# Gated convolution and linear-recurrence block with gated feed-forward, 512 tokens

A Trainium2 kernel in Tile, and a series of changes to it. Each change is traced through the code, then its result is given.

The kernel normalises 512 token rows, projects them, runs a gated depthwise convolution and a gated linear recurrence side by side, mixes them and ends with a feed-forward layer. For the large products each fp32 operand is split into a high and a low F32R part, and a tile product is the sum of three matmuls in a PSUM bank. Weights arrive in chunks: `load_chunk` brings a raw tile by DMA, `emit_to` splits it into a pair, and `weights` hands the pair out. The opening part stands under `tc.manual_schedule`, where transposes on the tensor engine turn the rows `xt` into the columns `h1p`, and the early matmuls fill banks `z`. Semaphores follow from the tracked reads and writes of each tile, taken in the order of the code.

## The inputs

The reference program's inputs, by name, type and shape:

~~~text
x: float32 [1, 512, 1024]
norm1_g: float32 [1, 1024]
w_in: float32 [1, 1024, 6656]
b_in: float32 [1, 6656]
conv_dw_w: float32 [1, 31, 1024]
conv_dw_b: float32 [1, 1024]
conv_ln_g: float32 [1, 1024]
conv_ln_b: float32 [1, 1024]
conv_w_out: float32 [1, 1024, 1024]
conv_b_out: float32 [1, 1024]
lru_conv_w: float32 [1, 4, 1280]
lru_conv_b: float32 [1, 1280]
lru_wa: float32 [1, 16, 80, 80]
lru_ba: float32 [1, 1280]
lru_wx: float32 [1, 16, 80, 80]
lru_bx: float32 [1, 1280]
lru_lambda: float32 [1, 1280]
lru_w_out: float32 [1, 1280, 1024]
w_mix_out: float32 [1, 1024, 1024]
norm2_g: float32 [1, 1024]
ffn_w1: float32 [1, 1024, 2816]
ffn_w3: float32 [1, 1024, 2816]
ffn_w2: float32 [1, 2816, 1024]
norm_f_g: float32 [1024]
~~~

## The kernel

This version passes the check below. Parts that the changes do not touch are left out, as marked.

~~~python
from contextlib import ExitStack, nullcontext
import concourse.bass as bass
import concourse.tile as tile
from concourse import mybir
from concourse.masks import make_identity
from concourse._compat import with_exitstack
F32 = mybir.dt.float32
F32R = mybir.dt.float32r
AF = mybir.ActivationFunctionType
ALU = mybir.AluOpType
P = 128
T = 512
D = 1024
DC = 1024
DR = 1280
DF = 2816
KC = 31
KL = 4
EPS = 1e-6
LRU_C = 8.0
NH, HB = 16, 80
NT = T // P
ND = D // P
NR = DR // P
NF = DF // P
SLOTS, SHORT = 63, 5
RAW = 4
HL = 5
AHEAD = 4
BEHIND = 5
WARM = 8
PACK = HB // 2
ROWS_G = HB + PACK
MEAN_LAG, LAG = 9, 7
LANE_IN, LANE_OUT, XB_LAG, STEP_ROOM, LOAD_AHEAD, GATE_LAG = 3, 0, 1, 8.3, 2, 2
PIECES = 3
OUT_PIECES = {0: "1", 1: "111", 2: "01", 3: "11", 4: "111", 5: "101", 6: "111", 7: "111", 8: "101", 9: "101", 10: "100"}
SEVEN = (1, 2, 3, 4, 5, 6, 7, 8, 9, 10)
BEGUN, BEGUN_LATER = (1, 2), (3,)
SUMS_AT, SUMS_STEP, SUMS_LAG, STORE_LAG = 3, 3, 2, 2
STORED_LAG = 3
SUMS_DENSE, SUMS_OWN, SUMS_EACH = 22, 40, (56, 68)
F_LATE, F_AT, OUT_MIX, MIX_LATE_LAG, LATE_LAG = 2, 6, 1, 2, 8
OUT_IN = 0
KEPT = {2: 1, 3: 2, 4: 3, 5: 4, 6: 5, 7: 6, 8: 7, 9: 7, 10: 7}
ROWS = [
    ("norm1_g", 8), ("b_in", 52), ("conv_dw_b", 8), ("conv_ln_g", 8), ("conv_ln_b", 8),
    ("conv_b_out", 8), ("lru_conv_b", 10),
    ("lru_lambda", 10), ("norm2_g", 8), ("lru_conv_w", 40),
    ("conv_dw_w", 248),
]
def head_rows(h):
    c0, c1, out = HB * h, HB * h + HB, []
    while c0 < c1:
        n = min(c1, P * (c0 // P + 1)) - c0
        out.append((c0 // P, c0 % P, c0 - HB * h, n))
        c0 += n
    return out
@with_exitstack
def tile_block(ctx, tc, a, out):
    nc = tc.nc
    pool = lambda name, bufs, **k: ctx.enter_context(tc.tile_pool(name=name, bufs=bufs, **k))
# ... lines 63 to 68 left out
    def tiles(tag, bufs):
        p_ = pool(tag, bufs)
        return lambda name, dtype=F32: p_.tile([P, T], dtype, tag=tag, name=name)
    longt, shortt = tiles("long", SLOTS), tiles("short", SHORT)
    def pairt(name, dtype=F32R):
        return longt(f"{name}h", dtype), longt(f"{name}l", dtype)
    def bank(name):
        return psum.tile([P, T], F32, tag="mm", name=name)
    def bank2(name):
        return psum2.tile([P, T], F32, tag="cv", name=name)
    vec, act, pe, pool_e = nc.vector, nc.scalar, nc.tensor, nc.gpsimd
    newest = {}
    put_off = []
    def sub(eng, o, x, y):
        return eng.tensor_tensor(out=o, in0=x, in1=y, op=ALU.subtract)
    def split_to(h, l, full, eng, copy=act.copy):
        copy(h, full)
        if eng is None:
            put_off.append((l, full, h.bitcast(F32)))
            return h, l
        last = sub(eng, l, full, h.bitcast(F32))
        newest["sub" if eng is pool_e else "low"] = last.ins
        return h, l
    first_steps = []
    def first_parts(h, l, full):
        def cast(cs):
            vec.tensor_copy(h[:, cs], full[:, cs])
        def low(cs):
            newest["sub"] = sub(pool_e, l[:, cs], full[:, cs], h[:, cs].bitcast(F32)).ins
        for f in (cast, low):
            first_steps.append([lambda f=f, cs=cs: f(cs) for cs in (slice(0, T), slice(T, 2 * T))])
        return h, l
    def copy_halves(h, full):
        act.copy(h[:, :T], full[:, :T])
        pool_e.tensor_copy(h[:, T:], full[:, T:])
    def lows_put_off(behind):
        while put_off:
            with tc.issue_after(behind):
                sub(vec, *put_off.pop(0))
    def split(name, full, eng, p_=None, copy=act.copy):
        p_ = p_ or pairt(name)
        return split_to(*p_, full, eng, copy)
    chunks = []
    held = {}
    emitted = [0]
    loaded_raw = {}
    def wchunk(key, src, kt, cols, where="hl", lo=pool_e, after=None):
        chunks.append((key, src, kt, cols, where, lo, after))
    def load_chunk(i):
        key, src, kt, cols = chunks[i][:4]
        raw = raws.tile([P, 1024], F32, tag="raw", name=f"raw_{key}")
        if i == 0:
            for k in range(0, kt, 4):
                nc.sync.dma_start(raw[:, k * cols : (k + 4) * cols].rearrange("p (k n) -> p k n", k=4), src[:, k : k + 4, :])
        elif callable(src):
            src(raw)
        else:
            newest["load"] = newest["any"] = nc.sync.dma_start(raw[:, : kt * cols].rearrange("p (k n) -> p k n", k=kt), src).ins
        loaded_raw[i] = raw
    def emit_chunk():
# ... lines 129 to 135 left out
        if where == "gate":
            hl = hls.tile([P, 2, 1024], F32R, tag="hl", name=f"hl_{key}")
# ... lines 138 to 140 left out
        elif where == "hl":
            hl = hls.tile([P, 2, 1024], F32R, tag="hl", name=f"hl_{key}")
            if emitted[0] == 1:
                h, l = first_parts(hl[:, 0, :n], hl[:, 1, :n], rv)
            else:
                h, l = split_to(hl[:, 0, :n], hl[:, 1, :n], rv, lo, act.copy if emitted[0] > 2 else copy_halves)
            held[key] = (h.rearrange("p (k n) -> p k n", k=kt), l.rearrange("p (k n) -> p k n", k=kt))
        else:
            held[key] = [
                split_to(longt(f"{key}h{i}", F32R), longt(f"{key}l{i}", F32R), rv[:, i * T : (i + 1) * T], lo)
                for i in range(2)
            ]
    def emit_to(n):
        while emitted[0] < min(len(chunks), n):
            emit_chunk()
    def weights(key, ahead=AHEAD):
        i = next(i for i, c in enumerate(chunks) if c[0] == key)
        emit_to(i + 1 + ahead)
        newest["at"] = i
        return held.pop(key)
    w_in = a["w_in"][0].rearrange("(k p) n -> p k n", p=P)
    def w_in_chunk(m):
        wchunk(f"in{m}", w_in[:, :, m * P : (m + 1) * P], ND, P, lo=vec if len(chunks) == 1 else pool_e)
    GLU, RX, RG, GA, GB = 0, 16, 26, 36, 44
    gate_view = lambda v: v.rearrange("p (g e m n) -> p g e m n", g=2, e=2, m=2)
    def gate_chunk(q):
        def load(raw):
            v = gate_view(raw[:, :640])
            for g, name in enumerate(("lru_wa", "lru_wx")):
                w = a[name][0, 2 * q : 2 * q + 2]
                nc.sync.dma_start(v[PACK:ROWS_G, g, :, 0, :], w.rearrange("h r c -> r h c"))
                nc.sync.dma_start(v[:PACK, g].rearrange("p e m n -> p (e m) n"), w.rearrange("h (m r) c -> r (h m) c", m=2))
        def below(rv, h):
            x, y_ = (gate_view(v)[:ROWS_G] for v in (rv, h))
            act.copy(y_[:, :, :, 0, :], x[:, :, :, 0, :])
            sub(pool_e, y_[:, :, :, 1, :], x[:, :, :, 0, :], y_[:, :, :, 0, :].bitcast(F32))
            newest["sub"] = pool_e.tensor_copy(y_[:PACK, :, :, 1, :], x[:PACK, :, :, 1, :]).ins
        wchunk(f"gate{q}", load, 1, 640, where="gate", after=below)
    ORDER = """u0 u1 rx0 rx1 gb0 rx2 u2 gb1 h0 rx3 h1 h2 u3 rx4 h3 u4 h4 gb2 h5 rx5 h6 rg0 rx6 h7 u5 rx7 h8 gb3 rg1 rg2 rx8 h9 h10 rg3 gb4 u6 h11 rx9 h12 u7 h13 gb5 rg4 rg5 rg6 ga0 gb6 h14 ga1 gb7 ga2 rg7 h15 ga3 rg8 ga4 ga5 rg9 ga6 ga7""".split()
    ORDER = [(t.rstrip("0123456789"), int(t.lstrip("abcdefghijklmnopqrstuvwxyz"))) for t in ORDER]
# ... lines 181 to 190 left out
    for j in range(8):
        for hf in range(2):
            wchunk(f"lo{j}_{hf}", lru_out[:, 5 * hf : 5 * hf + 5, j * P : (j + 1) * P], 5, P, lo=vec)
    conv_out = a["conv_w_out"][0].rearrange("(k p) n -> p k n", p=P)
    for j in [0, 4, 1, 5, 2, 6, 3, 7]:
        wchunk(f"co{j}", conv_out[:, :, j * P : (j + 1) * P], ND, P, lo=vec)
    dram = ctx.enter_context(tc.tile_pool(name="dram", bufs=1, space=bass.MemoryType.DRAM))
    IN_PLACE = ("t2", "t1", "t4", "t3")
    class Quartered:
        def __init__(self, name, w, kh, lo, parts=(), step=None, on_pool=(), put_off=()):
            self.name, self.w, self.kh = name, w, kh
            self.step = step or 1
            self.tile = lambda k, i: k + kh * i if self.step == 1 else 2 * k + i
            self.parts = {n: [None] * kh for n in parts}
            self.all_sums = [dram.tile([P, 4, T], F32, tag=f"{name}t_{k}", name=f"{name}t_{k}") for k in range(kh)]
            self.sums = {(n, k): self.all_sums[k][:, i, :] for i, n in enumerate(IN_PLACE) if n not in parts for k in range(kh)}
            self.at = {}
            def quarter(n, k):
                if n[0] == "t":
                    return self.sums[n, k]
                i, h = int(n[1]) - 1, int(n[2]) - 1
                return w[:, self.tile(k, i), h * T : (h + 1) * T]
            def chunk(key, of):
                def load(raw_t):
                    for i, q in enumerate(of):
                        nc.sync.dma_start(raw_t[:, i * T : (i + 1) * T], quarter(*q))
                for i, q in enumerate(of):
                    self.at[q] = (f"{name}{key}", i)
                wchunk(f"{name}{key}", load, len(of), T, lo=None if key in put_off else pool_e if key in on_pool else lo)
            for p_ in (("b11", "t1", "b21"), ("t2", "t3", "b22"), ("t4",)):
                p_ = [n for n in p_ if n not in parts]
# ... lines 222 to 226 left out
        def order(self):
            return [self.tile(k, i) for k in range(self.kh) for i in range(2)]
        def get(self, k, *names, ahead=AHEAD):
            out = []
            for n in names:
                if n in self.parts:
                    out.append(self.parts[n][k])
                    continue
                key, i = self.at[n, k]
                if key not in self.loaded:
                    self.loaded[key] = weights(key, ahead)
                h, l = self.loaded[key]
                out.append((h[:, i, :], l[:, i, :]))
            return out
        loaded = {}
        def make_sums(self, k):
            q = [raws.tile([P, 1024], F32, tag="raw", name=f"{self.name}ws{k}_{i}") for i in range(2)]
            for i, v in enumerate(q):
                nc.sync.dma_start(v, self.w[:, self.tile(k, i), :])
            (q11, q12), (q21, q22) = ((v[:, :T], v[:, T:]) for v in q)
            sub(vec, q22, q22, q12)
            sub(vec, q12, q12, q11)
            vec.tensor_tensor(out=q11, in0=q22, in1=q11, op=ALU.add)
# ... lines 250 to 262 left out
    KF = NF // 2
    f_sums = {k: dram.tile([P, 2, 2, 1024], F32, tag=f"fs{k}", name=f"fs{k}") for k in SEVEN}
    def f_quarter(n, k, w_, c0, c1):
        c, j = 4 * (int(n[1]) - 1), 2 * k + int(n[2]) - 1
        return w_[:, c + c0 : c + c1, j * P : (j + 1) * P]
    WHERE = {
# ... lines 269 to 271 left out
    def f_both(n, k, lo=vec):
        def load(raw_t):
            for i, w_ in enumerate((w1, w3)):
                if n[0] == "b":
                    src = f_quarter(n, k, w_, 0, 4)
                else:
                    c, e, _ = WHERE[n]
                    src = f_sums[k][:, i, int(c[1]), :].rearrange("p (k n) -> p k n", k=4)[:, :, e * P : (e + 1) * P]
                newest["any"] = nc.sync.dma_start(raw_t[:, i * T : (i + 1) * T].rearrange("p (k n) -> p k n", k=4), src).ins
        wchunk(f"f{n}_{k}", load, 8, P, lo=lo)
    def f_chunks(k, some=("b2", "t0", "t1")):
        for n in some:
            for i, w_ in enumerate((w1, w3)):
                if n == "b2":
                    src = w_[:, 4:8, 2 * k * P : 2 * (k + 1) * P]
                else:
                    src = f_sums[k][:, i, int(n[1]), :].rearrange("p (k n) -> p k n", k=4)
                wchunk(f"f{n}{i}_{k}", src, 4, 2 * P, lo=vec)
    def f_piece(k, i, c):
        quarters = (w1, w3)[i].rearrange("p (h n) c -> p n h c", n=2)[:, c, :, 2 * k * P : 2 * (k + 1) * P]
        return f"{k}_{i}_{c}", [quarters], f_sums[k][:, i].rearrange("p m (k c n) -> p c m k n", k=2, c=2)[:, c]
    def o_piece(k, c):
        four = outq.w.rearrange("p (k h) (e n) -> p h k e n", h=2, e=2)
        cs = slice(256 * c, 256 * c + 256)
        return f"o{k}_{c}", [four[:, h, k, :, cs] for h in range(2)], outq.all_sums[k][:, :, cs]
    def piece_load(name, halves, queue=nc.sync):
        raw = wsums.tile([P, 1024], F32, tag="wsum", name=f"fws{name}")
        n = 1024 // len(halves)
        for h, src in enumerate(halves):
            queue.dma_start(raw[:, h * n : h * n + n].rearrange("p (e n) -> p e n", n=256), src)
        return raw
# ... lines 303 to 312 left out
    def piece_store(raw, dest, queue=nc.sync):
        if len(dest.shape) == 4:
            dest = dest.rearrange("p m k n -> p (m k) n")
        return queue.dma_start(dest, raw.rearrange("p (m n) -> p m n", n=256))
# ... lines 317 to 337 left out
                    def stores():
                        with tc.issue_after(newest["load"]):
                            piece_store(raw, dest)
# ... lines 341 to 347 left out
    for k in BEGUN:
        for n in ("b11", "b21"):
            f_both(n, k, pool_e if (n, k) == ("b11", 2) else None if k == BEGUN[0] else vec)
    for k in BEGUN:
        f_both("t4", k, vec if k == BEGUN[0] else pool_e)
    for k in range(KF):
        if k in BEGUN + BEGUN_LATER:
# ... lines 355 to 360 left out
        else:
            for j in (2 * k, 2 * k + 1):
                wchunk(f"f1_{j}", w1[:, :, j * P : (j + 1) * P], ND, P, lo=vec if j else pool_e)
                wchunk(f"f3_{j}", w3[:, :, j * P : (j + 1) * P], ND, P, lo=vec)
            if k + 1 in SEVEN:
                for j in BEGUN_LATER:
# ... lines 367 to 369 left out
    x2_kept = [[dram.tile([P, T], F32, tag=f"x2k{t}{h}", name=f"x2k{t}{h}") for h in range(2)] for t in range(NT)]
    n_rows = sum(n for _, n in ROWS)
    n_first = ROWS[0][1]
    par = consts.tile([P, n_rows], F32, name="par")
    row_at = lambda c: (0, c) if c < n_first else (1 + (c - n_first) // P, (c - n_first) % P)
    at, col, parts = 0, {}, []
    for name, n in ROWS:
# ... lines 377 to 384 left out
        at += n
    rowt = [longt(f"rows{b}") for b in range(row_at(n_rows - 1)[0] + 1)]
    heads_b = longt("rowsh")
    pool_e.memset(heads_b[: 2 * NH, :P], 0.0)
    def load_head_rows():
        for g, name in enumerate(("lru_ba", "lru_bx")):
            nc.sync.dma_start(heads_b[g * NH : (g + 1) * NH, :HB], a[name][0].rearrange("(h p) -> h p", p=HB))
    def load_rows(i, queue=nc.sync):
        lo, m, src = parts[i]
        b, r = row_at(lo)
        queue.dma_start(rowt[b][r : r + m, :P], src)
    x_nat = a["x"].rearrange("b (t p) d -> p (b t) d", p=P)
    wide = [wsums.tile([P, 1024], F32, tag="wsum", name=f"x{t}") for t in range(PIECES)]
    xt = [[w[:, :T], w[:, T:]] for w in wide] + [[longt(f"x{t}{h}") for h in range(2)] for t in range(PIECES, NT)]
    def load_x(t):
        if t < PIECES:
            nc.sync.dma_start(wide[t], x_nat[:, t, :])
            return
        for h in range(2):
            nc.sync.dma_start(xt[t][h], x_nat[:, t, h * T : (h + 1) * T])
    eps_t = consts.tile([P, 1], F32, name="eps_t")
    vec.memset(eps_t, EPS)
    warm = consts.tile([P, 1], F32, name="warm")
    act.activation(warm, eps_t, AF.Sqrt)
    first = [i for i, (lo, _, _) in enumerate(parts) if lo < n_first]
    for i in first:
        load_rows(i, nc.scalar)
    bh = consts.tile([HB, 2 * NH], F32, name="bh")
    ident = consts.tile([P, P], F32, name="ident")
    make_identity(nc, ident)
    ones = consts.tile([P, P], F32, name="ones")
    vec.memset(ones, 1.0)
    onesr = consts.tile([P, P], F32R, name="onesr")
    act.copy(onesr, ones)
    wp = bank2("warm")
    for _ in range(WARM):
        pe.matmul(wp[:, :P], ones, ones, start=True, stop=True)
    load_x(0)
    load_x(1)
    def rows_turned(c0, c1):
        pt = bank2(f"par_ps{c0}")
        for c in range(c0, c1, P):
            m = min(P, c1 - c)
            pe.transpose(pt[:, c - c0 : c - c0 + m], rowt[row_at(c)[0]][:m, :P], ident[:m, :m])
        at = T - 2 * NH
        if c0:
            pe.transpose(pt[:, at:], heads_b[: 2 * NH, :P], ident[: 2 * NH, : 2 * NH])
        (vec.tensor_copy if c0 else act.copy)(par[:, c0:c1], pt[:, : c1 - c0])
        if c0:
            act.activation(bh, pt[:HB, at:], AF.Copy, scale=0.5)
    def pc(name, i):
        return par[:, col[name] + i : col[name] + i + 1]
    def mm3(ps, ws, xs, lo_last=False):
        n = 3 * len(ws)
        i = 0
        three = [((wh, xh), (wh, xl), (wl, xh)) for (wh, wl), (xh, xl) in zip(ws, xs)]
        if lo_last:
            three = [q[:2] for q in three] + [q[2:] for q in three]
        for l, r in (q for qs in three for q in qs):
            pe.matmul(ps, l, r, start=i == 0, stop=i == n - 1)
            i += 1
    def w_tiles(key, kt, ahead=AHEAD):
        h, l = weights(key, ahead)
        return [(h[:, k, :], l[:, k, :]) for k in range(kt)]
    stats = consts.tile([P, 3 * NT, 3], F32, name="stats")
    n_stats = [0]
    def rstd_mean(ss):
        vec.tensor_scalar(out=ss[:, 0:1], in0=ss[:, 0:1], scalar1=1.0 / D, scalar2=EPS, op0=ALU.mult, op1=ALU.add)
    def rstd_begin(half, junk, mean=True):
        i = n_stats[0]
        n_stats[0] += 1
        ss, r = stats[:, i, :2], stats[:, i, 2:3]
        act.activation(junk, half, AF.Square, accum_out=ss[:, 0:1])
        if mean:
            rstd_mean(ss)
        return ss, r
    def rstd_end(begun, half, junk, invert=True):
        ss, r = begun
        act.activation(junk, half, AF.Square, accum_out=ss[:, 1:2])
        newest["root"] = act.activation(r, ss[:, 1:2], AF.Sqrt, scale=1.0 / D, bias=ss[:, 0:1]).ins
        if invert:
            vec.reciprocal(r, r)
        return r
    def rstd_of(halves, junk, between=None):
        begun = rstd_begin(halves[0], junk[0])
        if between:
            between()
        return rstd_end(begun, halves[1], junk[1])
    def turn_half(name, rows, gname, dest, hf, bk, some):
        cs = slice(hf * 256, hf * 256 + 256)
        for c in some:
            ps = bk[c % len(bk)](f"{name}{hf}{c}")
            for t in range(2):
                src = rows[2 * hf + t][c // 4][:, (c % 4) * P : (c % 4 + 1) * P]
                pe.transpose(ps[:, t * P : (t + 1) * P], src, ident)
            g = pc(gname, c)
            h, l = (v[:, cs] for v in dest[c])
            last_h = act.activation(h, ps[:, :256], AF.Copy, scale=g)
            last = vec.scalar_tensor_tensor(out=l, in0=ps[:, :256], scalar=g, in1=h.bitcast(F32), op0=ALU.mult, op1=ALU.subtract)
        return last_h.ins, last.ins
    def spot(c, ps):
        return ((c % 4, c // 4 * 256), ((0, 1, 2, 0, 3, 4, 5, 3)[c], c in (3, 7) and 256))[len(ps) == 6]
    def turn_rows(t, ps, half=None):
        some = (range(ND), (0, 3, 1, 2, 4, 7, 5, 6))[len(ps) == 6]
        for c in some if half is None else some[4 * half : 4 * half + 4]:
            b, at = spot(c, ps)
            at += P * (t % 2)
            pe.transpose(ps[b][:, at : at + P], xt[t][c // 4][:, (c % 4) * P : (c % 4 + 1) * P], ident)
    def turned_parts(hf, ps, some=range(ND), between={}):
        cs = slice(hf * 256, hf * 256 + 256)
        for c in some:
            g = pc("norm1_g", c)
            b, at = spot(c, ps)
            p_ = ps[b][:, at : at + 256]
            h, l = (v[:, cs] for v in h1p[c])
            act.activation(h, p_, AF.Copy, scale=g)
            vec.scalar_tensor_tensor(out=l, in0=p_, scalar=g, in1=h.bitcast(F32), op0=ALU.mult, op1=ALU.subtract)
            for f in between.get(c, ()):
                f()
    def norm_sum(c):
        h, l = (v[:, HALVES[0]].bitcast(F32) for v in h1p[c])
        hn = shortt(f"hn{c}")[:, HALVES[0]]
        vec.tensor_tensor(out=hn, in0=h, in1=l, op=ALU.add)
        return hn
    def norm_scale(c, hn, by):
        vec.tensor_tensor(out=hn, in0=hn, in1=by, op=ALU.mult)
        act.copy(h1p[c][0][:, HALVES[0]], hn)
    def norm_low(c, hn):
        h, l = (v[:, HALVES[0]] for v in h1p[c])
        sub(pool_e if c % 2 else vec, l, hn, h.bitcast(F32))
    def parts_of(pair_tiles, cs=slice(0, T)):
        return [(h[:, cs], l[:, cs]) for h, l in pair_tiles]
    h1p = [pairt(f"h1{c}") for c in range(ND)]
    def half_sum(t):
        i = n_stats[0]
        n_stats[0] += 1
        ss, r = stats[:, i, :2], stats[:, i, 2:3]
        vec.tensor_tensor_reduce(out=shortt(f"n1j{t}1"), in0=xt[t][1], in1=xt[t][1], scale=1.0 / D, scalar=EPS, op0=ALU.mult, op1=ALU.add, accum_out=ss[:, 1:2])
        return ss, r
    def root(t, begun):
        ss, r = begun
        act.activation(shortt(f"n1j{t}0"), xt[t][0], AF.Square, accum_out=ss[:, 0:1])
        act.activation(r, ss[:, 0:1], AF.Sqrt, scale=1.0 / D, bias=ss[:, 1:2])
        return r
    def first_sums(t):
        return root(t, half_sum(t))
    def scale_half(t, h, r, on_act=False):
        if on_act:
            act.activation(xt[t][h], xt[t][h], AF.Copy, scale=r)
        else:
            vec.tensor_scalar(out=xt[t][h], in0=xt[t][h], scalar1=r, scalar2=None, op0=ALU.mult)
    HALVES = [slice(0, 256), slice(256, 512)]
    EARLY = 2
    EARLY_IN = [(GLU + j + 8 * o) for j in range(EARLY) for o in range(2)]
    early = []
    def early_first():
        m = EARLY_IN[0]
        early.append((m, w_tiles(f"in{m}", ND, 0), bank(f"z{m}")))
        _, ws, ps = early[0]
        order = [(0, 0), (0, 1), (0, 2), (1, 0), (0, 3), (1, 1), (0, 4), (0, 5), (2, 0), (1, 2), (2, 1), (0, 6), (2, 2), (1, 3)]
        order += [(0, 7), (2, 3), (1, 4), (1, 5), (2, 4), (2, 5), (1, 6), (2, 6), (2, 7), (1, 7)]
        xs = parts_of(h1p, HALVES[0])
        for n, (m, c) in enumerate(order):
            (wh, wl), (xh, xl) = ws[c], xs[c]
            l, r = ((wh, xh), (wh, xl), (wl, xh))[m]
            pe.matmul(ps[:, HALVES[0]], l, r, start=n == 0, stop=n == len(order) - 1)
    def early_mm(i, hf):
        m = EARLY_IN[i]
        if hf == 0:
            early.append((m, w_tiles(f"in{m}", ND, 0), bank(f"z{m}")))
        _, ws, ps = early[i]
        mm3(ps[:, HALVES[hf]], ws, parts_of(h1p, HALVES[hf]), lo_last=hf == 0)
    def early_scaled(i, by):
        z = early[i][2][:, HALVES[0]]
        vec.tensor_tensor(out=z, in0=z, in1=by, op=ALU.mult)
    def early_whole(i):
        m = EARLY_IN[i]
        early.append((m, w_tiles(f"in{m}", ND, 0), bank(f"z{m}")))
        mm3(early[i][2], early[i][1], parts_of(h1p), lo_last=True)
    ET = mybir.EngineType
    with tc.manual_schedule(engines={ET.PE, ET.Activation, ET.DVE, ET.SP, ET.Pool}):
        turned = [(bank if q < 5 else bank2)(f"tx0{q}") for q in range(6)]
        r0 = first_sums(0)
        vec.reciprocal(r0, r0)
        turn_rows(0, turned)
        rows_turned(0, n_first)
        s1 = half_sum(1)
        turn_rows(1, turned)
        emit_to(1)
        casts, lows = first_steps
        casts[0]()
        lows[0]()
        load_chunk(1)
        load_x(2)
        load_x(3)
        load_chunk(2)
        load_chunk(3)
        turned_parts(0, turned, between={0: (casts[1], lows[1])})
        early_first()
        emit_to(2)
        r1 = root(1, s1)
        r2 = half_sum(2)
        root(2, r2)
        vec.reciprocal(r2[1], r2[1])
        early_mm(1, 0)
        junk = [shortt(f"n1j3{h}") for h in range(2)]
        r3 = rstd_begin(xt[3][0], junk[0])
        for h in range(2):
            scale_half(2, h, r2[1])
        turned = [(bank2, bank)[q // 2](f"tx1{q}") for q in range(4)]
        turn_rows(2, turned)
        r3 = rstd_end(r3, xt[3][1], junk[1])
        for h in range(2):
            scale_half(3, h, r3)
        vec.reciprocal(r1, r1)
        spread = longt("rspread")
        for t, r in enumerate((r0, r1)):
            vec.tensor_scalar(out=spread[:, t * P : (t + 1) * P], in0=ones, scalar1=r, scalar2=None, op0=ALU.mult)
        load_head_rows()
        for i in range(len(parts)):
            if i not in first:
                load_rows(i)
        emit_to(3)
        turn_rows(3, turned)
        rp = bank("rp")
        for t in range(2):
            pe.transpose(rp[:, t * P : (t + 1) * P], spread[:, t * P : (t + 1) * P], ident)
        turned_parts(1, turned)
        early_mm(2, 0)
        by = longt("by")[:, HALVES[0]]
        act.copy(by, rp[:, HALVES[0]])
        emit_to(4)
        early_mm(0, 1)
        hn = {}
        def to_norm(c0, c1):
            for c in range(c0, c1 + (c1 == ND)):
                if c < ND:
                    hn[c] = norm_sum(c)
                    norm_scale(c, hn[c], by)
                if c:
                    norm_low(c - 1, hn[c - 1])
        to_norm(0, 3)
        emit_to(5)
        early_scaled(0, by)
        early_mm(1, 1)
        to_norm(3, 4)
        rows_turned(n_first, n_rows)
        for m, n in ((GLU, 16), (GB, 8)):
            cols = par[:, col["b_in"] + m : col["b_in"] + m + n]
            act.activation(cols, cols, AF.Copy, scale=0.5)
        to_norm(4, 6)
        early_scaled(1, by)
        to_norm(6, 8)
        early_mm(2, 1)
        early_scaled(2, by)
        early_whole(3)
    h1 = parts_of(h1p)
    sm = consts.tile([P, 4, NR], F32, name="sm")
    c4, c8 = (consts.tile([P, NR], F32, name=n) for n in ("c4", "c8"))
    def decay_rates():
        lam = par[:, col["lru_lambda"] : col["lru_lambda"] + NR]
        ps = bank("sm")
        neg, ab, inv, po = (ps[:, i * NR : i * NR + NR] for i in range(4))
        lo, e, s, s2 = (sm[:, i, :] for i in range(4))
        vec.tensor_scalar(out=neg, in0=lam, scalar1=-1.0, scalar2=None, op0=ALU.mult)
        vec.tensor_tensor(out=ab, in0=lam, in1=neg, op=ALU.max)
        vec.tensor_scalar(out=lo, in0=neg, scalar1=0.0, scalar2=None, op0=ALU.max)
        act.activation(e, ab, AF.Exp, scale=-1.0)
        act.activation(inv, e, AF.Copy, bias=2.0)
        vec.reciprocal(inv, inv)
        vec.tensor_tensor(out=s, in0=inv, in1=e, op=ALU.mult)
        act.activation(s2, s, AF.Square)
        n_terms = 9
        act.activation(po, s2, AF.Copy, scale=1.0 / (2 * n_terms - 1))
        for k in range(n_terms - 2, 0, -1):
            vec.scalar_tensor_tensor(out=po, in0=po, scalar=1.0 / (2 * k + 1), in1=s2, op0=ALU.add, op1=ALU.mult)
# ... lines 661 to 664 left out
    def b_in(m):
        return pc("b_in", m)
    ready = {m: ps for m, _, ps in early}
    def in_mm(m):
        if m in ready:
            return ready.pop(m)
        ws = w_tiles(f"in{m}", ND, 0)
        ps = bank(f"z{m}")
        mm3(ps, ws, h1)
        return ps
# ... lines 675 to 677 left out
    def dw(c, s):
        return pc("conv_dw_w", (KC - 1 - s) * 8 + c)
    def conv_lane(k):
        for c in range(k, 8, 2):
# ... lines 682 to 687 left out
            for s in range(1, KC):
                vec.scalar_tensor_tensor(out=acc[:, s:], in0=u[c][:, : T - s], scalar=dw(c, s), in1=acc[:, s:], op0=ALU.mult, op1=ALU.add)
                yield True
            if len(ended) == 1:
                total.append(longt("lnmt"))
            if ended:
                vec.tensor_tensor(out=total[0], in0=total[0] if len(ended) > 1 else ended[0], in1=acc, op=ALU.add)
            ended.append(u[c])
            yield len(ended) > 1
            for _ in range(LANE_OUT):
                yield False
            act.copy(u[c], acc)
            yield False
    def column_mean(name, tot, scale):
        ps = bank2(f"{name}p")
        for i, v in enumerate(tot):
            pe.matmul(ps, onesr, v, start=i == 0, stop=i == 1)
        act.activation(ps, ps, AF.Copy, scale=scale)
        return ps
    def conv_norm():
        tot = split("lnms", total[0], vec)
        yield True
        for _ in range(MEAN_LAG):
            yield True
        mean = column_mean("lnm", tot, 1.0 / DC)
        yield True
        tot = bank2("lnvt")
        for c in range(8):
            sub(vec, u[c], u[c], mean)
            q = tot if c == 0 else shortt(f"sq{c}")
            act.activation(q, u[c], AF.Square)
            yield True
            if c:
                vec.tensor_tensor(out=tot, in0=tot, in1=q, op=ALU.add)
                yield True
        tot = split("lnvs", tot, vec)
        yield True
        for _ in range(LAG):
            yield True
        rs = column_mean("lnv", tot, 1.0 / DC)
        act.activation(rs, rs, AF.Sqrt, bias=eps_t)
        vec.reciprocal(rs, rs)
        for _ in range(6):
            yield True
        for c in range(8):
            vec.tensor_tensor(out=u[c], in0=u[c], in1=rs, op=ALU.mult)
            yield True
            act.activation(u[c], u[c], AF.Silu, scale=pc("conv_ln_g", c), bias=pc("conv_ln_b", c))
            un.append(split(f"un{c}", u[c], vec))
            yield True
    lanes += [conv_lane(0), conv_lane(1)]
    norm = conv_norm()
    def beside_one():
        for _ in range(4 * len(lanes)):
            lane = lanes.pop(0)
            made = next(lane, None)
            if made is not None:
                lanes.append(lane)
            if made:
                return True
            if not lanes:
                break
        return not lanes and next(norm, False)
    def run_beside(n):
        for _ in range(n):
            if not beside_one():
                break
            room[0] -= 1
    def later(steps, after=0):
        held_back.append([at_step[0] + after, steps])
# ... lines 758 to 770 left out
    def stt(cost=1, **k):
        room[0] -= cost
        return vec.scalar_tensor_tensor(**k)
    def tt(cost=1, **k):
        room[0] -= cost
        return vec.tensor_tensor(**k)
    def step(base, j):
        ps = in_mm(base + j)
        at_step[0] += 1
        room[0] = min(room[0], 0) + STEP_ROOM
        return ps
    def end_step():
        load_ahead()
        run_due()
        cast_ahead()
        run_beside(int(max(room[0], 0)))
    def move(f, *args):
        f(*args)
        yield 0
    def glu(j, pv, pg):
        act.activation(pv, pv, AF.Identity, scale=0.5, bias=b_in(GLU + j))
        sg = shortt(f"sg{j}")
        act.activation(sg, pg, AF.Tanh, scale=0.5, bias=b_in(GLU + 8 + j))
        yield 0
        uj = longt(f"u{j}")
        stt(out=uj, in0=sg, scalar=1.0, in1=pv, op0=ALU.add, op1=ALU.mult)
        u.append(uj)
# ... lines 798 to 837 left out
    def heads(h, banks):
        for g, ps in enumerate(banks):
            t = longt(f"tg{h}_{g}")
            act.activation(t[:HB], ps[:HB], AF.Tanh, scale=0.5, bias=bh[:, g * NH + h : g * NH + h + 1])
            later(move(turn_back, h, g, t), 1)
            yield 0
    def turn_back(h, g, t):
        for tl, r, o, n in head_rows(h):
            if (tl, g) not in turned_back:
                turned_back[tl, g] = longt(f"th{tl}_{g}")
            nc.sync.dma_start(turned_back[tl, g][r : r + n, :], t[o : o + n, :])
            rows_back[tl] = rows_back.get(tl, 0) + n
            if rows_back[tl] == 2 * P:
                later(gates(tl), GATE_LAG)
# ... lines 852 to 863 left out
    def gates(j):
        th, i_ = (turned_back.pop((j, g)) for g in range(2))
        r_ = bank(f"gr{j}")
        A = longt(f"ea{j}")
# ... lines 868 to 880 left out
    def cast_ahead():
        to = min(newest["at"] + AHEAD, emitted[0] + 2)
        emit_to(to)
    def load_ahead():
        at = newest["at"] + AHEAD
        for i in range(at, at + LOAD_AHEAD):
            if i < len(chunks) and i not in loaded_raw and i >= emitted[0]:
                load_chunk(i)
# ... lines 889 to 902 left out
    def sig(base, j, ps, dest, name):
        dest[j] = longt(f"{name}{j}")
        act.activation(dest[j], ps, AF.Sigmoid, bias=b_in(base + j))
        yield 0
    def half_sig(j, ps):
        sgb[j] = longt(f"sgb{j}")
        act.activation(sgb[j], ps, AF.Tanh, scale=0.5, bias=b_in(GB + j))
        yield 0
# ... lines 911 to 969 left out
    LO, HI = HALVES
    class Sevenfold:
        def __init__(self, q, lag=0, behind=False):
            self.lag, self.kept, self.behind = lag, 0, behind
            self.q, self.uv, self.ops, self.waiting = q, [], [], []
            self.name, self.kh = q.name, q.kh
        def tile(self, j, make):
            k, i = (j % self.kh, j // self.kh) if self.q.step == 1 else divmod(j, 2)
            if i == 0:
                self.uv.append((longt(f"{self.name}u{k}"), longt(f"{self.name}v{k}")))
            for dst, cs in zip(self.uv[k], HALVES):
                make(cs, dst[:, HALVES[i]])
            if i:
                self.waiting.append((k, *self.uv[k]))
                self.release(self.kept)
        def release(self, keep=0):
            while len(self.waiting) > keep:
                self.pair(*self.waiting.pop(0))
        def pair(self, k, ua, va):
# ... lines 989 to 998 left out
            self.ops.append((u_, sp, e, va))
        def product(self, banks, i, x_, w_, start, stop, again=False, cs=slice(0, T)):
            (xh, xl), (wh, wl) = x_, w_
            ts = slice(i * P, (i + 1) * P)
            for n, (l_, r_) in enumerate(((xh, wh), (xh, wl), (xl, wh))):
                pe.matmul(banks[i][:, cs], l_[:, ts], r_[:, cs], start=start and n == 0, stop=stop and n == 2, skip_group_check=again)
        def run(self, sums, begun, end):
# ... lines 1006 to 1009 left out
            def split_late():
                k = len(late)
                if k < kh:
                    late.append((split(f"{n}eb{k}", self.ops[k][2], vec), split(f"{n}vb{k}", self.ops[k][3], vec)))
# ... lines 1014 to 1030 left out
            def second(k, wb22, wt2, wt3):
                e, va = late[k]
                todo = [(r7, quarter(e, HI), wt3), (r1, quarter(va, LO), wt2), (r2, quarter(e, LO), wb22)]
                ends = k == kh - 1
                order = [(r, i) for i in range(2) for r in (1, 2)] + [(0, 0), (0, 1)] if ends else [(r, i) for r in range(3) for i in range(2)]
                for r, i in order:
                    self.product(todo[r][0], i, *todo[r][1:], r != 1 and k == 0, ends, r == 1)
            def third(i, ks, closing=kh - 1, cs=slice(0, T), banks=None, opening=None):
                for k in ks:
                    self.product(banks or r1, i, quarter(late[k][1], HI), *get(k, "t4"), k == opening, k == closing, not banks, cs)
# ... lines 1041 to 1053 left out
    for n, j in enumerate(mixq.order()):
# ... lines 1055 to 1059 left out
        m7.tile(j, lambda cs, dst: add(dst, o[:, cs], yb[j][:, cs]))
# ... lines 1061 to 1074 left out
    f_full = []
    def full(dst, c, cs):
        newest["full"] = pool_e.tensor_tensor(out=dst, in0=h2p[c][0][:, cs].bitcast(F32), in1=h2p[c][1][:, cs].bitcast(F32), op=ALU.add).ins
    def mix_end(second, plus, r1, r2, r7, third):
        made = []
        def store():
            with tc.issue_after(newest["any"]):
                piece_store(*made.pop(0))
# ... lines 1083 to 1088 left out
        def scale(t, i, r):
            newest["scaled"] = vec.tensor_scalar(out=sc[t][i], in0=x2[t][i], scalar1=r, scalar2=None, op0=ALU.mult).ins
        def scaled(t, h, some=(0, 1)):
            r = rstd_end(begun[t], x2[t][h], sc[t][h])
            for i in range(2):
                if i in some:
                    scale(t, i, r)
                nc.sync.dma_start(x2_kept[t][i][:, :], x2[t][i])
            return r
# ... lines 1098 to 1137 left out
    def due_sums():
        while sums_due:
            with tc.issue_after(newest["now"]), tc.issue_after(newest["low"]):
                piece_sums(*sums_due.pop(), vec)
# ... lines 1142 to 1155 left out
    def ffn_out(j, p1, p3):
        s_ = shortt(f"si{j}")
        act.activation(s_, p1, AF.Silu)
        def make(cs, dst):
            newest["now"] = vec.tensor_tensor(out=dst, in0=s_[:, cs], in1=p3[:, cs], op=ALU.mult).ins
        o7.tile(j, make)
# ... lines 1162 to 1165 left out
    def f_inputs():
        for k in range(4):
# ... lines 1168 to 1177 left out
            for n, p_, cs in (("s1", s12, LO), ("s2", s12, HI), ("s3", s34, LO), ("s4", s34, HI)):
                f_in[n].append(tuple(v[:, cs] for v in p_))
    def f_product(k, got, ps, x_, w_, again=False, ahead=AHEAD, between=None):
        both = w_ == "b11" or k in BEGUN + BEGUN_LATER and w_ not in ("t2", "t1")
        n, e, first = WHERE.get(w_, (None,) * 3)
# ... lines 1183 to 1203 left out
    def out_of(c, dst):
        act.activation(c[:, LO], c[:, LO], AF.Silu)
        newest["now"] = vec.tensor_tensor(out=dst, in0=c[:, LO], in1=c[:, HI], op=ALU.mult).ins
    class Seven:
        def __init__(self, k):
            self.k, self.got, self.c21 = k, {}, None
            self.uv = longt(f"ou{k}"), longt(f"ov{k}")
        def half(self, bank_2=bank2, between=None, **kw):
            k = self.k
            self.r1, self.r2 = bank(f"fr1_{k}"), bank_2(f"fr2_{k}")
            f_product(k, self.got, self.r1, "a11", "b11", **kw)
            if not between:
                self.copy()
            f_product(k, self.got, self.r2, "a12", "b21", between=between, **kw)
        def copy(self):
            self.c11 = shortt(f"c11_{self.k}")
            act.copy(self.c11, self.r1)
        def first(self):
            add(self.c11, self.r2, self.c11)
            out_of(self.c11, self.uv[0][:, LO])
# ... lines 1224 to 1231 left out
        def fourth_end(self):
            self.c21 = longt(f"c21_{self.k}")
            act.copy(self.c21, self.r4)
# ... lines 1235 to 1337 left out
    def finish(t):
        o = [shortt(f"of{t}{i}") for i in range(2)]
        def scaled(i):
            vec.tensor_tensor(out=o[i], in0=x2[t][i], in1=gf[i], op=ALU.mult)
        def between():
            for i in range(2):
                scaled(i)
# ... lines 1345 to 1349 left out
    def finish_both(plus, r1, third, ks):
        split = ks[-2]
        to = lambda cs, b_: add(x2[3][0][:, cs], b_[:, cs], x2[3][0][:, cs])
        with tc.manual_schedule(engines={ET.PE, ET.Activation, ET.DVE, ET.SP}):
# ... lines 1354 to 1386 left out
            nc.scalar.dma_start(o_nat[:, 3, T:], o[3][1])
    def out_end(second, plus, r1, r2, r7, third):
        kh, hold = outq.kh, 5
        second()
# ... lines 1391 to 1406 left out
_INS = [
# ... lines 1408 to 1412 left out
_OUTS = [((1, T, D), "float32")]
def kernel(**inputs):
# ... lines 1415 to 1421 left out
    for name in _INS:
        arr = _np.ascontiguousarray(inputs[name])
        arrays[f"in_{name}_dram"] = arr
        args[name] = nc.dram_tensor(f"in_{name}_dram", arr.shape, _mybir.dt.from_np(arr.dtype), kind="ExternalInput").ap()
    outs = [
        nc.dram_tensor(f"out_{i}_dram", shape, _mybir.dt.from_np(_np.dtype(dtype)), kind="ExternalOutput").ap()
# ... lines 1428 to 1434 left out
~~~

## The check

Each version is built for the chip and then run in the instruction-level simulator with its race detector on. The run must end, and the outputs must be finite and agree with the reference within bounds. A version can fail by a data race (a PSUM bank conflict among them), a semaphore race, a deadlock, NaN or inf, wrong values, a read of memory that it has not written, or a refusal by the build. The simulator fills memory that was never written with NaN and refuses most reads of bytes that still belong to an earlier tile. Tile gives a tile its slot at its first write; tiles of one tag take their slots in the order in which the code first writes them, while other ready work may be reordered; a deadlock over slots is found when the kernel is built.

## Change 1, to the kernel above

~~~diff
--- before.py
+++ after.py
@@ -541,8 +541,8 @@
         m = EARLY_IN[0]
         early.append((m, w_tiles(f"in{m}", ND, 0), bank(f"z{m}")))
         _, ws, ps = early[0]
-        order = [(0, 0), (0, 1), (0, 2), (1, 0), (0, 3), (1, 1), (0, 4), (0, 5), (2, 0), (1, 2), (2, 1), (0, 6), (2, 2), (1, 3)]
-        order += [(0, 7), (2, 3), (1, 4), (1, 5), (2, 4), (2, 5), (1, 6), (2, 6), (2, 7), (1, 7)]
+        order = [(0, 0), (0, 1), (1, 0), (0, 2), (1, 1), (0, 3), (1, 2), (2, 0), (2, 1), (2, 2), (0, 4), (2, 3), (1, 3), (0, 5)]
+        order += [(1, 4), (0, 6), (1, 5), (2, 4), (0, 7), (2, 5), (2, 6), (1, 6), (2, 7), (1, 7)]
         xs = parts_of(h1p, HALVES[0])
         for n, (m, c) in enumerate(order):
             (wh, wl), (xh, xl) = ws[c], xs[c]
~~~

The change reorders the 24 matmuls that `early_first` issues into one half of its bank, leaving operands, `start` and `stop` rules as they were. Two things are to be checked: whether `order` still names each pair of product and `c` exactly once, and whether every `wl`, `xh` and `xl` slice is written before the matmul that now reads it, without a circular wait between engines.

The two lists hold 14 and 10 entries, 24 in all, for three products times eight values of `c`. Sorted by product, `m` = 0, `m` = 1 and `m` = 2 each occur with 0 to 7 once. The first entry is still (0, 0) and the last still (1, 7), so `start=n == 0` opens the group and `stop` closes it on unchanged operands. All 24 write `ps[:, HALVES[0]]`, so only the order of the fp32 additions differs.

`turned_parts(0, turned, between={0: (casts[1], lows[1])})` stands before `early_first()` and writes `h` and `l` of `HALVES[0]` for all eight `c`. Of the low weights, `lows[0]()` writes columns 0 to 511, which are `c` 0 to 3, and `lows[1]` writes 512 to 1023 at the first trip of `turned_parts`. Even (2, 0), now at `n` = 7, has its writer in earlier code.

Those writers wait for chunk 0's load, for the casts, and for transposes that the tensor engine has ahead of these matmuls. None of them reads the `z` bank, so every wait points backwards and no circle closes.

Verdict: it passes the check.

Result: the version passed the check.

## Change 2, to the kernel above

~~~diff
--- before.py
+++ after.py
@@ -28,7 +28,7 @@
 HL = 5
 AHEAD = 4
 BEHIND = 5
-WARM = 8
+WARM = 13
 PACK = HB // 2
 ROWS_G = HB + PACK
 MEAN_LAG, LAG = 9, 7
@@ -511,7 +511,7 @@
         act.copy(h1p[c][0][:, HALVES[0]], hn)
     def norm_low(c, hn):
         h, l = (v[:, HALVES[0]] for v in h1p[c])
-        sub(pool_e if c % 2 else vec, l, hn, h.bitcast(F32))
+        sub(vec, l, hn, h.bitcast(F32))
     def parts_of(pair_tiles, cs=slice(0, T)):
         return [(h[:, cs], l[:, cs]) for h, l in pair_tiles]
     h1p = [pairt(f"h1{c}") for c in range(ND)]
@@ -616,25 +616,20 @@
         emit_to(4)
         early_mm(0, 1)
         hn = {}
-        def to_norm(c0, c1):
-            for c in range(c0, c1 + (c1 == ND)):
-                if c < ND:
-                    hn[c] = norm_sum(c)
-                    norm_scale(c, hn[c], by)
-                if c:
-                    norm_low(c - 1, hn[c - 1])
-        to_norm(0, 3)
-        emit_to(5)
-        early_scaled(0, by)
+        for c in range(ND + 1):
+            if c < ND:
+                hn[c] = norm_sum(c)
+                norm_scale(c, hn[c], by)
+            if c:
+                norm_low(c - 1, hn[c - 1])
+            if c == 4:
+                early_scaled(0, by)
         early_mm(1, 1)
-        to_norm(3, 4)
         rows_turned(n_first, n_rows)
         for m, n in ((GLU, 16), (GB, 8)):
             cols = par[:, col["b_in"] + m : col["b_in"] + m + n]
             act.activation(cols, cols, AF.Copy, scale=0.5)
-        to_norm(4, 6)
         early_scaled(1, by)
-        to_norm(6, 8)
         early_mm(2, 1)
         early_scaled(2, by)
         early_whole(3)
~~~

The change raises `WARM`, puts every `norm_low` on the vector engine, merges the `to_norm` calls into one loop and drops `emit_to(5)`. Two things are to be checked: whether the rewrites of `h1p` in `HALVES[0]` stay behind the early matmuls reading the unscaled values and ahead of `early_whole(3)`, and whether the `hn` tiles and the later fifth chunk find slots without a circular wait.

`early_first()`, `early_mm(1, 0)` and `early_mm(2, 0)`, the matmuls on unscaled `HALVES[0]`, stand above the loop. The three `early_mm(i, 1)` read `h1p` in `HALVES[1]` alone. The loop's writes to `h` and `l` overlap what the matmuls on unscaled values read, so the tracked dependencies hold them back. Nine trips run, and the last does `norm_low(7)`, ahead of `early_whole(3)`. Each of the first three `z` banks gets its `early_scaled` once, after both its halves are summed. The `start` of a bank's second half does no damage to the finished sum of its first half, because the Trainium skill's page "PSUM — Partial Sum Buffer" says that it clears bits, not data.

`hn[c]` is first written on trip `c` and last read on trip `c + 1`, so two are live against `SHORT` = 5. `norm_low(c - 1)` on the vector engine waits for an `act.copy` whose input that engine wrote one trip earlier.

`weights` calls `emit_to(i + 1 + ahead)` before `held.pop(key)`, so the fifth chunk is split before any use. Its request now stands behind `early_whole(3)`, the last early reader, so a wait for a slot points backwards. The 13 warm-up matmuls are closed groups in `wp`.

Verdict: it passes the check.

Result: the version passed the check.

## Change 3, on top of change 2

~~~diff
--- before.py
+++ after.py
@@ -604,34 +604,17 @@
         for i in range(len(parts)):
             if i not in first:
                 load_rows(i)
-        emit_to(3)
         turn_rows(3, turned)
-        rp = bank("rp")
-        for t in range(2):
-            pe.transpose(rp[:, t * P : (t + 1) * P], spread[:, t * P : (t + 1) * P], ident)
+        emit_to(4)
         turned_parts(1, turned)
         early_mm(2, 0)
-        by = longt("by")[:, HALVES[0]]
-        act.copy(by, rp[:, HALVES[0]])
-        emit_to(4)
         early_mm(0, 1)
-        hn = {}
-        for c in range(ND + 1):
-            if c < ND:
-                hn[c] = norm_sum(c)
-                norm_scale(c, hn[c], by)
-            if c:
-                norm_low(c - 1, hn[c - 1])
-            if c == 4:
-                early_scaled(0, by)
-        early_mm(1, 1)
         rows_turned(n_first, n_rows)
         for m, n in ((GLU, 16), (GB, 8)):
             cols = par[:, col["b_in"] + m : col["b_in"] + m + n]
             act.activation(cols, cols, AF.Copy, scale=0.5)
-        early_scaled(1, by)
-        early_mm(2, 1)
-        early_scaled(2, by)
+        for i in (1, 2):
+            early_mm(i, 1)
         early_whole(3)
     h1 = parts_of(h1p)
     sm = consts.tile([P, 4, NR], F32, name="sm")
~~~

The change removes `rp`, `by`, the norm loop and the `early_scaled` calls, moves `emit_to(4)` ahead of `turned_parts(1, turned)`, and runs `early_mm(1, 1)` and `early_mm(2, 1)` in a loop. Two things are to be checked: whether chunk casts at the new place find their raw and `hl` slots, and whether `HALVES[0]` of `h1p` and the `z` banks carries the factors `r0` and `r1`.

`emit_to(2)` has already split two chunks, so the moved `emit_to(4)` splits the third and fourth. Their raw tiles were requested by `load_chunk(2)` and `load_chunk(3)`, which makes four raws against `RAW = 4` and four pairs against `HL = 5`. The casts read raws and write pairs. They touch neither `turned` nor `h1p`, so standing ahead of `turned_parts(1, turned)` closes no circle.

`r0` and `r1` are the reciprocal roots of rows 0 to 127 and 128 to 255. `turn_rows(0, turned)` and `turn_rows(1, turned)` transpose `xt[0]` and `xt[1]` as loaded, since `scale_half` is called only with `t` = 2 and 3. `turned_parts` multiplies by `norm1_g` alone. The version it starts from brought the factors in through `by`, in `norm_scale` for `h1p` and in `early_scaled` for the banks. Both calls are gone, and `spread` is filled from `r0` and `r1` with its transposes into `rp` removed.

So `HALVES[0]` of `h1p` holds the input times the gain without its normalisation, for the early banks and, through `h1 = parts_of(h1p)`, for every later `in_mm`. Tokens 0 to 255 come out wrong.

Verdict: it gives wrong values.

Result: the version gave wrong values.

~~~text
output 0 (1, 512, 1024): relative error 2.923e-02 (under 2e-2 is asked for); farthest at (0, 220, 155): -26.182628631591797 for -32.23874282836914
~~~

## Change 4, on top of change 2

~~~diff
--- before.py
+++ after.py
@@ -89,18 +89,14 @@
         last = sub(eng, l, full, h.bitcast(F32))
         newest["sub" if eng is pool_e else "low"] = last.ins
         return h, l
-    first_steps = []
     def first_parts(h, l, full):
-        def cast(cs):
-            vec.tensor_copy(h[:, cs], full[:, cs])
-        def low(cs):
+        for cs in (slice(0, T), slice(T, 2 * T)):
+            (pool_e if cs.start else vec).tensor_copy(h[:, cs], full[:, cs])
             newest["sub"] = sub(pool_e, l[:, cs], full[:, cs], h[:, cs].bitcast(F32)).ins
-        for f in (cast, low):
-            first_steps.append([lambda f=f, cs=cs: f(cs) for cs in (slice(0, T), slice(T, 2 * T))])
         return h, l
     def copy_halves(h, full):
         act.copy(h[:, :T], full[:, :T])
-        pool_e.tensor_copy(h[:, T:], full[:, T:])
+        act.copy(h[:, T:], full[:, T:])
     def lows_put_off(behind):
         while put_off:
             with tc.issue_after(behind):
@@ -537,26 +533,25 @@
     EARLY = 2
     EARLY_IN = [(GLU + j + 8 * o) for j in range(EARLY) for o in range(2)]
     early = []
-    def early_first():
+    def early_first(between):
         m = EARLY_IN[0]
         early.append((m, w_tiles(f"in{m}", ND, 0), bank(f"z{m}")))
         _, ws, ps = early[0]
-        order = [(0, 0), (0, 1), (0, 2), (1, 0), (0, 3), (1, 1), (0, 4), (0, 5), (2, 0), (1, 2), (2, 1), (0, 6), (2, 2), (1, 3)]
-        order += [(0, 7), (2, 3), (1, 4), (1, 5), (2, 4), (2, 5), (1, 6), (2, 6), (2, 7), (1, 7)]
+        order = [(0, 0), (0, 1), (1, 0), (0, 2), (1, 1), (0, 3), (1, 2), (2, 0), (2, 1), (2, 2), (0, 4), (2, 3), (1, 3), (0, 5)]
+        order += [(1, 4), (0, 6), (1, 5), (2, 4), (0, 7), (2, 5), (2, 6), (1, 6), (2, 7), (1, 7)]
         xs = parts_of(h1p, HALVES[0])
         for n, (m, c) in enumerate(order):
             (wh, wl), (xh, xl) = ws[c], xs[c]
             l, r = ((wh, xh), (wh, xl), (wl, xh))[m]
             pe.matmul(ps[:, HALVES[0]], l, r, start=n == 0, stop=n == len(order) - 1)
+            if n == 0:
+                between()
     def early_mm(i, hf):
         m = EARLY_IN[i]
         if hf == 0:
             early.append((m, w_tiles(f"in{m}", ND, 0), bank(f"z{m}")))
         _, ws, ps = early[i]
         mm3(ps[:, HALVES[hf]], ws, parts_of(h1p, HALVES[hf]), lo_last=hf == 0)
-    def early_scaled(i, by):
-        z = early[i][2][:, HALVES[0]]
-        vec.tensor_tensor(out=z, in0=z, in1=by, op=ALU.mult)
     def early_whole(i):
         m = EARLY_IN[i]
         early.append((m, w_tiles(f"in{m}", ND, 0), bank(f"z{m}")))
@@ -566,27 +561,29 @@
         turned = [(bank if q < 5 else bank2)(f"tx0{q}") for q in range(6)]
         r0 = first_sums(0)
         vec.reciprocal(r0, r0)
-        turn_rows(0, turned)
+        r1 = first_sums(1)
+        scale_half(0, 0, r0)
+        turn_rows(0, turned, 0)
+        scale_half(0, 1, r0, True)
         rows_turned(0, n_first)
-        s1 = half_sum(1)
-        turn_rows(1, turned)
+        vec.reciprocal(r1, r1)
+        scale_half(1, 0, r1)
+        turn_rows(1, turned, 0)
         emit_to(1)
-        casts, lows = first_steps
-        casts[0]()
-        lows[0]()
+        scale_half(1, 1, r1)
+        turn_rows(0, turned, 1)
         load_chunk(1)
         load_x(2)
         load_x(3)
         load_chunk(2)
         load_chunk(3)
-        turned_parts(0, turned, between={0: (casts[1], lows[1])})
-        early_first()
+        turned_parts(0, turned, range(4))
+        early_first(lambda: (turn_rows(1, turned, 1), turned_parts(0, turned, range(4, ND))))
+        r2 = half_sum(2)
         emit_to(2)
-        r1 = root(1, s1)
-        r2 = half_sum(2)
         root(2, r2)
+        early_mm(1, 0)
         vec.reciprocal(r2[1], r2[1])
-        early_mm(1, 0)
         junk = [shortt(f"n1j3{h}") for h in range(2)]
         r3 = rstd_begin(xt[3][0], junk[0])
         for h in range(2):
@@ -596,42 +593,22 @@
         r3 = rstd_end(r3, xt[3][1], junk[1])
         for h in range(2):
             scale_half(3, h, r3)
-        vec.reciprocal(r1, r1)
-        spread = longt("rspread")
-        for t, r in enumerate((r0, r1)):
-            vec.tensor_scalar(out=spread[:, t * P : (t + 1) * P], in0=ones, scalar1=r, scalar2=None, op0=ALU.mult)
+        emit_to(3)
         load_head_rows()
         for i in range(len(parts)):
             if i not in first:
                 load_rows(i)
-        emit_to(3)
         turn_rows(3, turned)
-        rp = bank("rp")
-        for t in range(2):
-            pe.transpose(rp[:, t * P : (t + 1) * P], spread[:, t * P : (t + 1) * P], ident)
+        emit_to(4)
         turned_parts(1, turned)
         early_mm(2, 0)
-        by = longt("by")[:, HALVES[0]]
-        act.copy(by, rp[:, HALVES[0]])
-        emit_to(4)
         early_mm(0, 1)
-        hn = {}
-        for c in range(ND + 1):
-            if c < ND:
-                hn[c] = norm_sum(c)
-                norm_scale(c, hn[c], by)
-            if c:
-                norm_low(c - 1, hn[c - 1])
-            if c == 4:
-                early_scaled(0, by)
-        early_mm(1, 1)
         rows_turned(n_first, n_rows)
         for m, n in ((GLU, 16), (GB, 8)):
             cols = par[:, col["b_in"] + m : col["b_in"] + m + n]
             act.activation(cols, cols, AF.Copy, scale=0.5)
-        early_scaled(1, by)
-        early_mm(2, 1)
-        early_scaled(2, by)
+        for i in (1, 2):
+            early_mm(i, 1)
         early_whole(3)
     h1 = parts_of(h1p)
     sm = consts.tile([P, 4, NR], F32, name="sm")
~~~

The change scales `xt[0]` and `xt[1]` before their transposes, removes the later scaling, and issues part of the turning inside `early_first` through `between`. Two things are to be checked: whether each half of `xt[0]` and `xt[1]` is scaled before `turn_rows` reads it, and whether the work in `between` precedes every matmul needing `h1p[4]` to `h1p[7]` and leaves the open accumulation intact.

`first_sums(0)` and `first_sums(1)` read the raw rows before any scaling. `scale_half(0, 0, r0)` precedes `turn_rows(0, turned, 0)`, whose `c` are 0, 3, 1, 2 and lie in `xt[0][0]`. `scale_half(0, 1, r0, True)` precedes `turn_rows(0, turned, 1)`. `vec.reciprocal(r1, r1)` and `scale_half(1, 0, r1)` precede `turn_rows(1, turned, 0)`, and `scale_half(1, 1, r1)` precedes the lambda with `turn_rows(1, turned, 1)`. All four halves are scaled once, before their transposes.

The matmul at `n` = 0 is (0, 0), whose operands come from `emit_to(1)` and `turned_parts(0, turned, range(4))`. `between()` then turns and writes `c` 4 to 7, and the first matmul that needs one, (0, 4), is at `n` = 10.

By `spot`, these transposes write `turned` tiles 3, 4 and 5. Each tile is a 2 KiB bank, still to be read, so `z` cannot share it. The Trainium skill's page "PSUM — Partial Sum Buffer" confines the clearing of written bits to the output's own bank, so the open sum survives. The matmul at `n` = 0 waits only for work issued ahead of it: should its bank need a slot of `turned`, tiles 0, 1 and 2 were read in full by `turned_parts(0, turned, range(4))`. So no circle closes.

Verdict: it passes the check.

Result: the version passed the check.
